# A change to a kernel

A Trainium2 kernel in Tile. Each change is traced through the code before it is run; then its result is given, and at the end why.

## The inputs

From the reference program:

~~~python
D_MODEL = 1024
BATCH = 1
SEQ = 256
DEPTH = 1
N_MEM = 256
D_FF = 2816
NORM_EPS = 1e-6
NEG_INF = -1e30
FORCE_SCORE = 1e4
NSA_HEADS = 8
NSA_GROUPS = 2
NSA_HPG = NSA_HEADS // NSA_GROUPS
NSA_HEAD_DIM = 64
CMP_BLOCK = 32
CMP_STRIDE = 16
CMP_HIDDEN = 256
SEL_BLOCK = 64
SEL_TOPK = 16
WINDOW = 512
WIN_QBLOCK = 128
SEL_QCHUNK = 16
REL_BUCKETS = 32
REL_MAX_DIST = 128
DN_HEADS = 4
DN_HEAD_DIM = 128
DN_CONV = 4
DN_CHUNK = 64
X_HEADS = 4
X_HEAD_DIM = 128
N_BRANCH = 3
NSA_Q = NSA_HEADS * NSA_HEAD_DIM
NSA_KV = NSA_GROUPS * NSA_HEAD_DIM
DN_W = DN_HEADS * DN_HEAD_DIM
X_W = X_HEADS * X_HEAD_DIM
IN_SPLITS = (NSA_Q, 6 * NSA_KV, 3 * NSA_HEADS, 3 * DN_W, DN_HEADS, DN_HEADS, DN_W, X_W)
IN_WIDTH = NSA_Q + 6 * NSA_KV + 3 * NSA_HEADS + 3 * DN_W + 2 * DN_HEADS + DN_W + X_W
DEPTH_2 = 2
D_CONV = D_MODEL // 2
D_POOL = D_MODEL // 2
CONV_K = 31
POOL_WINDOWS = (2, 4, 8, 16)
N_POOL_GROUPS = len(POOL_WINDOWS)
POOL_GROUP = D_POOL // N_POOL_GROUPS
N_BRANCHES = 2
def setup_inputs(seed=0):
    out = dict(first_inputs(seed))
    for name, value in second_inputs(seed + 1).items():
        if name != "x":
            out[name + "_2"] = value
    return out
def setup_inputs(seed=0):
    import zlib
    import numpy as np
    out = dict(_drawn_inputs(seed))
    spreads = {}
    factors = {'ffn1_pre_norm': 2.872,
     'ffn1_post_norm': 4.124,
     'cmp_pos_k': 8.0,
     'dn_out_norm': 3.703,
     'mem_norm': 8.0,
     'mix_post_norm': 4.019,
     'ffn2_pre_norm': 4.852,
     'ffn2_post_norm': 6.469,
     'mixer_norm_g_2': 5.493,
     'b_ada_2': 3.068,
     'conv_b_2': 8.0,
     'conv_ln_g_2': 8.0,
     'conv_ln_b_2': 8.0,
     'b_conv_out_2': 8.0,
     'pool_scale_2': 3.626,
     'ffn_norm_g_2': 3.329,
     'b_router_group_2': 8.0,
     'b_router_expert_2': 8.0}
    for name, (base, spread) in spreads.items():
        noise = np.random.default_rng([zlib.crc32(name.encode()), seed]).standard_normal(out[name].shape)
        drawn = base * np.exp(spread * noise) if base else spread * noise
        out[name] = jnp.asarray(drawn.astype(out[name].dtype))
    for name, factor in factors.items():
        out[name] = (out[name] * factor).astype(out[name].dtype)
    return out
~~~

## The kernel

This version passes the check below. Parts that the changes do not touch are left out, as marked.

~~~python
import ml_dtypes
import numpy as np
from collections import deque
from contextlib import ExitStack
import concourse.bass as bass
import concourse.bacc as bacc
import concourse.tile as tile
from concourse import mybir
from concourse.bass_utils import run_bass_kernel_spmd
F32 = mybir.dt.float32
F32R = mybir.dt.float32r
BF16 = mybir.dt.bfloat16
AF = mybir.ActivationFunctionType
ALU = mybir.AluOpType
AX = mybir.AxisListType
PSUM = bass.MemoryType.PSUM
T = 256
KD = 8
EPS = 1e-6
def fm(v):
    return np.ascontiguousarray(np.asarray(v).reshape(-1, 128).T)
def blocks(w, order):
    w = np.asarray(w)
    kc, nc_ = w.shape[0] // 128, w.shape[1] // 128
    w4 = w.reshape(kc, 128, nc_, 128).transpose(0, 2, 1, 3)
    ks = [o[0] for o in order]
    ns = [o[1] for o in order]
    b = w4[ks, ns]
    return np.ascontiguousarray(b.reshape(-1, 16, 128, 128).transpose(0, 2, 1, 3).reshape(-1, 128, 2048))
def order_nk(kc, nc_):
    return [(k, n) for n in range(nc_) for k in range(kc)]
def order_kn(kc, nc_):
    return [(k, n) for k in range(kc) for n in range(nc_)]
class Packer:
    def __init__(self):
        self.parts = []
        self.off = {}
        self.width = 0
    def add(self, name, arr):
        arr = np.asarray(arr)
        arr = arr.reshape(arr.shape[0], -1)
        if arr.shape[0] < 128:
            arr = np.concatenate([arr, np.zeros((128 - arr.shape[0], arr.shape[1]), np.float32)], 0)
        self.off[name] = (self.width, arr.shape[1])
        self.parts.append(arr)
        self.width += arr.shape[1]
    def array(self):
        return np.ascontiguousarray(np.concatenate(self.parts, 1).astype(np.float32, copy=False))
def pack_ffn(w_gate, w_up, w_down):
    wg = np.asarray(w_gate)
    both = np.concatenate([wg, np.asarray(w_up)], 1)
    nh = wg.shape[1] // 128
    order = []
    for j in range(nh):
        order += [(k, j) for k in range(KD)] + [(k, nh + j) for k in range(KD)]
    return blocks(both, order), blocks(w_down, order_kn(nh, KD))
def bucket(dist):
    exact = 16
    d = np.maximum(dist, 1).astype(np.float32)
    lb = exact + (np.log(d / np.float32(exact)) / np.float32(np.log(128 / exact)) * np.float32(16)).astype(np.int32)
    return np.where(dist < exact, dist, np.minimum(lb, 31))
# ... lines 62 to 66 left out
    same = (i[:, None] // 64) == (i[None, :] // 64)
# ... lines 68 to 91 left out
DN_SCALE = 128 ** -0.5
CAP = 32
NE = 128 // CAP
MR = 9
YL = 1
ME = 4
SH = 6
GM = 15
RC = 2
GS = 16
PL = 2
LN = ()
LP = 0
WE = 0
OFF = {'ffn1': 2, 'ffn2': 2}
WA, WB, WL, WR = 20, 14, 14, 20
SM = 2
SG = 0
W_IN_DN = 1304
def pack(inp):
    I = {n: np.asarray(v) for n, v in inp.items()}
# ... lines 113 to 120 left out
    for f in ("ffn1", "ffn2"):
        d[f + "_gu"], d[f + "_dn"] = pack_ffn(I[f + "_w_gate"][0], I[f + "_w_up"][0], I[f + "_w_down"][0])
    d["xT"] = np.ascontiguousarray(I["x"][0].T.reshape(KD, 128, T).transpose(1, 0, 2))
    d["memT"] = np.ascontiguousarray(I["mem"][0].T.reshape(KD, 128, T).transpose(1, 0, 2))
    w = I["w_in"][0]
    cols = []
    dn = W_IN_DN
    for base_c in (dn + 512, dn, dn + 1024):
        cols.append(np.arange(base_c, base_c + 512))
    kv = lambda i, gg: np.arange(512 + i * 128 + gg * 64, 512 + i * 128 + gg * 64 + 64)
    for i in (0, 1):
        for gg in (0, 1):
            cols += [kv(i, gg), kv(i, gg)]
    for i in (2, 4):
        cols.append(np.arange(512 + i * 128, 512 + i * 128 + 128))
    for c in range(4):
        cols += [np.arange(c * 64, c * 64 + 64), np.arange((4 + c) * 64, (4 + c) * 64 + 64)]
    cols.append(np.arange(3360, 3872))
    cols.append(np.arange(2848, 3360))
    cols = np.concatenate(cols)
    wp = w[:, cols]
# ... lines 142 to 144 left out
    wt = w[:, tk]
    d["wtok"] = np.ascontiguousarray(wt.reshape(2, 4, 128, 288).transpose(0, 2, 1, 3).reshape(2, 128, 1152))
    mkv = I["w_mem_kv"][0]
    d["memk"] = blocks(mkv[:, 0:512], order_nk(KD, 4))
    d["memv"] = np.ascontiguousarray(mkv[:, 512:1024].reshape(2, 4, 128, 512).transpose(0, 2, 1, 3).reshape(2, 128, 2048))
    d["wbg"] = blocks(I["w_branch_gate"][0], order_nk(KD, 24))
    for n in ("nsa", "dn", "mem"):
# ... lines 152 to 157 left out
    for n in ("k", "v"):
        w1 = I[f"cmp_{n}_w1"][0]
        d["cw1" + n] = np.ascontiguousarray(w1.reshape(2, 8, 128, 256).transpose(0, 2, 1, 3).reshape(2, 128, 2048))
        w2 = I[f"cmp_{n}_w2"][0].reshape(2, 128, 64).transpose(1, 0, 2)
        if n == "k":
            w2 = np.concatenate([w2, w2], 2)
        mix.add("cw2" + n, w2)
        pos = I["cmp_pos_" + n][0].reshape(16, 2, 64)
        mix.add("pos" + n, pos.transpose(1, 2, 0).reshape(128, 16))
    mix.add("rel", np.concatenate([I["rel_bias"], np.full((1, 8), -1e30, np.float32)], 0))
    cw = I["dn_conv_w"][0]
    cw = np.concatenate([cw[:, 512:1024], cw[:, 0:512], cw[:, 1024:1536]], 1)
    mix.add("dnw", cw.reshape(4, 12, 128).transpose(2, 1, 0))
    mix.add("alog", np.broadcast_to(I["dn_a_log"][0], (128, 4)))
    mix.add("dtb", np.broadcast_to(I["dn_dt_bias"][0], (128, 4)))
    mix.add("dn_out_norm", I["dn_out_norm"][0].reshape(128, 1))
    l2 = g["l2"]
    i = np.arange(128)
# ... lines 176 to 180 left out
    ic = np.zeros((4, 16), np.float32)
    for gi, wd in enumerate((2, 4, 8, 16)):
        ic[gi] = 1.0 / np.minimum(np.arange(1, 17), wd)
    l2.add("icount", np.broadcast_to(ic, (128, 4, 16)))
    base.add("c", fm(I["c_2"][0]))
    for l in range(2):
# ... lines 187 to 189 left out
        for n in ("conv_b", "conv_ln_g", "conv_ln_b", "b_conv_out", "pool_scale"):
            l2.add(f"{n}{l}", fm(q(n)))
        l2.add(f"conv_w{l}", q("conv_w").reshape(31, 4, 128).transpose(2, 1, 0))
        l2.add(f"wr{l}", np.concatenate([q("w_router_group"), q("w_router_expert")], 1).reshape(KD, 128, 36).transpose(1, 0, 2))
        l2.add(f"br{l}", np.broadcast_to(np.concatenate([q("b_router_group"), q("b_router_expert")]), (128, 36)))
        wa = q("w_ada").reshape(KD, 128, 3, 4, 512).transpose(2, 0, 1, 3, 4)
        d[f"ada{l}"] = np.ascontiguousarray(wa.reshape(24, 128, 2048))
        w = q("w_in")
        o = np.concatenate([np.concatenate([np.arange(512 + c * 128, 640 + c * 128), np.arange(c * 128, c * 128 + 128)]) for c in range(4)]
                           + [np.arange(1024, 3584)])
        d[f"pin{l}"] = blocks(w[:, o], order_nk(KD, 28))
        d[f"pco{l}"] = blocks(q("w_conv_out"), order_nk(4, KD))
        pw = q("pool_w").reshape(4, 128, 2, 128).transpose(1, 0, 2, 3)
        d[f"ppw{l}"] = np.ascontiguousarray(pw.reshape(128, 1024))
        d[f"pout{l}"] = blocks(q("w_out"), order_nk(KD, KD))
        gu = np.concatenate([q("w_expert_gate"), q("w_expert_up")], 2)
        d[f"egu{l}"] = np.ascontiguousarray(gu.reshape(32, 2, 4, 128, 512).transpose(0, 1, 3, 2, 4).reshape(32, 2, 128, 2048))
        d[f"edn{l}"] = np.ascontiguousarray(q("w_expert_down").reshape(32, 2, 128, 1024).transpose(0, 2, 1, 3).reshape(32, 128, 2048))
    for n, p in g.items():
        d["c_" + n] = p.array() if n not in ("mixb", "l2b") else p.array().astype(ml_dtypes.bfloat16)
    return d, {n: p.off for n, p in g.items()}
class Split:
    def __init__(self, body, raw, hw, eng):
        self.b, self.raw, self.hw, self.eng = body, raw, hw, eng
        self.parts = [None, None]
    def __getitem__(self, i):
        if self.parts[i] is None:
            b, hw = self.b, self.hw
            hi = b.hl.tile([128, 1024], F32R, name="hi", tag="hi", bufs=b.nhl)
            lo = b.hl.tile([128, 1024], F32R, name="lo", tag="lo", bufs=b.nhl)
            src = self.raw[:, i * hw:(i + 1) * hw]
            b.nc.scalar.copy(hi[:, 0:hw], src)
            b.nsplit += 1
            eng = b.nc.gpsimd if b.share and b.nsplit % b.share == 0 else self.eng
            eng.tensor_tensor(lo[:, 0:hw], src, hi[:, 0:hw].bitcast(F32), ALU.subtract)
            self.parts[i] = (hi, lo)
        return self.parts[i]
class Sums:
    def __init__(self, body, n, name, preload=None, keepwarm=0):
        self.b, self.n, self.i, self.name, self.pre = body, n, 0, name, preload
        self.ss = body.psw([128, T], name=name)
        self.keepwarm = keepwarm
    def add(self, x):
        b = self.b
        sq = b.wk.tile([128, T], F32, name="sq", tag=b.sq[0], bufs=b.sq[1])
        b.nc.scalar.activation(sq, x, AF.Square)
        self.last = b.nc.tensor.matmul(self.ss, lhsT=b.C("ones"), rhs=sq, start=self.i == 0, stop=self.i == self.n - 1)
        self.i += 1
        if self.i == self.pre:
            b.preload(AF.Sqrt, sq)
    def step(self, k, x):
        self.add(x)
        if self.i == self.n:
            if self.keepwarm:
                self.b.warm(self.keepwarm, self.last)
            self.r = self.b.rsq(self.ss, 1024, self.name + "r")
class Body:
    def __init__(self, tc, a, off, es, ring=4, hl=3):
# ... lines 248 to 250 left out
        self.cp = es.enter_context(tc.tile_pool(name="const", bufs=1))
        self.ring = es.enter_context(tc.tile_pool(name="ring", bufs=ring))
# ... lines 253 to 256 left out
        self.keep = es.enter_context(tc.tile_pool(name="keep", bufs=1))
        self.dram = es.enter_context(tc.tile_pool(name="dram", bufs=1, space=bass.MemoryType.DRAM))
        self.tiles = {}
        self.load_consts("base", self.cp)
        self.x = self.keep.tile([128, KD, T], F32, name="x")
        for k in range(0, KD, 2):
            nc.sync.dma_start(self.x[:, k:k + 2, :], a["xT"][:, k:k + 2, :])
        zf = self.keep.tile([128, 1], F32, name="zf")
        nc.vector.memset(zf, 0.0)
        self.zr = self.keep.tile([128, 1], F32R, name="zr")
        nc.vector.tensor_copy(self.zr, zf)
    def load_consts(self, grp, pool):
        w = sum(x[1] for x in self.off[grp].values())
        t = pool.tile([128, w], self.a["c_" + grp].dtype, name="c_" + grp, bufs=1)
        self.nc.scalar.dma_start(t, self.a["c_" + grp])
        for n, (o, ww) in self.off[grp].items():
            self.tiles[n] = t[:, o:o + ww]
    def phase(self, name, es, n1=6, nw=4, sq=("sq", 2)):
        self.sq = sq
        self.wk = es.enter_context(self.tc.tile_pool(name=name, bufs=2, reuse_waits="tile"))
        self.ps = es.enter_context(self.tc.tile_pool(name=name + "ps", bufs=1, space=PSUM, reuse_waits="tile"))
        self.n1 = n1
        self.nw = nw
    def C(self, name, i=None, n=1):
        t = self.tiles[name]
        return t if i is None else t[:, i:i + n]
    S = C
    def load(self, ap, w=2048, queue=None):
        pool = self.seq.popleft()
        self.seq.append(pool)
        t = pool.tile([128, 2048], F32, name="raw", tag="raw")
        (queue or self.nc.sync).dma_start(t[:, 0:w], ap)
        return t
    def split(self, raw, w=2048, eng=None):
        return Split(self, raw, w // 2, eng or self.loeng)
    def early(self, ap):
        self.first = self.wslot(ap)
        self.first[0], self.first[1]
    def wslot(self, ap, eng=None):
        return self.split(self.load(ap), eng=eng)
    def mm3(self, out, w, b, x, k, start, stop):
        nc = self.nc
        hi, lo = w[b // 8]
        b = b % 8
        xh, xl = x
        wh, wl = hi[:, b * 128:(b + 1) * 128], lo[:, b * 128:(b + 1) * 128]
        nc.tensor.matmul(out, lhsT=wh, rhs=xh[:, k, :], start=start, stop=False)
        nc.tensor.matmul(out, lhsT=wh, rhs=xl[:, k, :], start=False, stop=False)
        nc.tensor.matmul(out, lhsT=wl, rhs=xh[:, k, :], start=False, stop=stop)
    def mm3t(self, out, w, k, n, x, tt, start, stop):
        nc = self.nc
        hi, lo = w
        xh, xl = x
        tk = slice(tt * 128, tt * 128 + 128)
        c = slice(k[1] * n, k[1] * n + n)
        k = k[0]
        nc.tensor.matmul(out, lhsT=xh[:, k, tk], rhs=hi[:, c], start=start, stop=False)
        nc.tensor.matmul(out, lhsT=xh[:, k, tk], rhs=lo[:, c], start=False, stop=False)
        nc.tensor.matmul(out, lhsT=xl[:, k, tk], rhs=hi[:, c], start=False, stop=stop)
    def psw(self, shape, name="w", dt=F32):
        return self.ps.tile(shape, dt, name=name, tag="w", bufs=self.nw)
    def xsplit(self, src, hi, lo):
        nc = self.nc
        nc.scalar.copy(hi, src)
        nc.vector.tensor_tensor(lo, src, hi.bitcast(F32), ALU.subtract)
    def rsq(self, ss_ps, n, name, eps="eps", pool=None):
        nc = self.nc
        s = self.t1([128, T], name + "s")
        r = (pool or self.keep).tile([128, T], F32, name=name, tag="rr", bufs=1)
        nc.scalar.activation(s, ss_ps, AF.Sqrt, bias=self.C(eps), scale=1.0 / n)
        nc.vector.reciprocal(r, s)
        return r
    def sumsq(self, chunks, name):
        st = Sums(self, len(chunks), name)
        for c in chunks:
            st.add(c)
        return st.ss
    def normed(self, x, gain, r):
        nc = self.nc
        uh = self.b1.tile([128, KD, T], F32R, name="uh", tag="uh")
        ul = self.b1.tile([128, KD, T], F32R, name="ul", tag="ul")
        for k in range(KD):
            u = self.t1([128, T], "u")
            nc.vector.scalar_tensor_tensor(u, x[:, k, :], self.S(gain, k), r, ALU.mult, ALU.mult)
            self.xsplit(u, uh[:, k, :], ul[:, k, :])
        return uh, ul
    def scaled(self, gain):
        nc = self.nc
        uh = self.b1.tile([128, KD, T], F32R, name="uh", tag="uh")
        ul = self.b1.tile([128, KD, T], F32R, name="ul", tag="ul")
        def step(k, x):
            nc.scalar.activation(uh[:, k, :], x, AF.Copy, scale=self.S(gain, k))
            nc.vector.scalar_tensor_tensor(ul[:, k, :], x, self.S(gain, k), uh[:, k, :].bitcast(F32), ALU.mult, ALU.subtract)
        return (uh, ul), step
    def postnorm(self, x, h, ss, gain, name, steps=()):
        nc = self.nc
        r = self.rsq(ss, 1024, name + "r")
        for k in range(KD):
            t = self.t1([128, T], "t")
            nc.vector.scalar_tensor_tensor(t, h[k], self.S(gain, k), r, ALU.mult, ALU.mult)
            (nc.vector if k % 3 == 2 else nc.gpsimd).tensor_tensor(x[:, k, :], t, x[:, k, :], ALU.add)
            for f in steps:
                f(k, x[:, k, :])
    def preload(self, func, dep):
        d = self.wk.tile([128, 1], F32, name="pre", tag="pre", bufs=2)
        self.nc.scalar.activation(d, dep[:, 0:1], func, scale=0.0, bias=self.C("eps"))
    def half(self, name):
        t = self.keep.tile([128, KD], F32, name="half_" + name)
        self.nc.vector.tensor_scalar(t, self.C(name), 0.5, None, ALU.mult)
        self.tiles["half_" + name] = t
        return "half_" + name
    def accs(self):
        return [self.ps.tile([128, 2, T], F32, name=f"acc{i}", tag=f"acc{i}") for i in range(4)]
    def warm(self, n, *after):
        with ExitStack() as es:
            for i in after:
                es.enter_context(self.tc.issue_after(i.ins))
            ps = self.psw([128, 512], "warm")
            for _ in range(n):
                self.nc.tensor.matmul(ps, lhsT=self.zr.to_broadcast([128, 128]), rhs=self.zr.to_broadcast([128, 512]), start=True, stop=True)
    def zero_banks(self, acc):
        for t in acc:
            self.zero(t.rearrange("p a b -> p (a b)"))
    def ffn(self, x, name, u, r, steps, side=None, extra=9):
        with ExitStack() as es:
            self.extra_ring(es, extra)
            self.phase(name, es)
            return self.ffn_body(x, name, u, r, steps, side)
    def ffn_body(self, x, name, u, r, steps, side, mid=None, gap=None):
        nc, a = self.nc, self.a
        self.psw([128, 512], "w")
        acc = self.accs()
        NH = a[name + "_gu"].shape[0]
# ... lines 390 to 394 left out
        def down(jj, acts, st=None):
# ... lines 396 to 409 left out
        for j in range(NH):
# ... lines 411 to 416 left out
            gr = self.wk.tile([128, 2, T], F32, name="gr", tag="gr", bufs=2)
# ... lines 418 to 422 left out
            ah = self.wk.tile([128, 1, T], F32R, name="ah", tag="ah", bufs=5)
            al = self.wk.tile([128, 1, T], F32R, name="al", tag="al", bufs=5)
# ... lines 425 to 439 left out
        for _ in side:
            pass
        self.share = 0
        st = Sums(self, KD, name + "qss", preload=2)
# ... lines 444 to 450 left out
    def dense(self, w, b0, x, out, kn=KD):
        for k in range(kn):
            self.mm3(out, w, b0 + k, x, k, k == 0, k == kn - 1)
    def mem_load(self, es):
        p = self.mp = es.enter_context(self.tc.tile_pool(name="memx", bufs=1, reuse_waits="tile"))
        self.memx = p.tile([128, KD, T], F32, name="memx")
        self.nc.sync.dma_start(self.memx, self.a["memT"])
    def mem_norm(self):
        nc = self.nc
        p, m = self.mp, self.memx
        r = self.rsq(self.sumsq([m[:, k, :] for k in range(KD)], "mss"), 1024, "mr", pool=p)
        mh = p.tile([128, KD, T], F32R, name="mh")
        ml = p.tile([128, KD, T], F32R, name="ml")
        for k in range(KD):
            u = self.t1([128, T], "u")
            nc.vector.scalar_tensor_tensor(u, m[:, k, :], self.C("mem_norm", k), r, ALU.mult, ALU.mult)
            self.xsplit(u, mh[:, k, :], ml[:, k, :])
        self.memn = (mh, ml)
    def mem_k(self):
        nc, a = self.nc, self.a
        self.mK = self.b1.tile([128, 4, T], F32, name="mK")
        self.mV = self.b1.tile([128, 2, 512], F32, name="mV")
        for sl in range(2):
            w = self.wslot(a["memk"][sl])
            for i in range(2):
                ps = self.psw([128, T], name="mk")
                self.dense(w, i * KD, self.memn, ps)
                nc.scalar.copy(self.mK[:, sl * 2 + i, :], ps)
    def mem_v(self):
        nc, a = self.nc, self.a
        ws = [self.wslot(a["memv"][sl]) for sl in range(2)]
        ps = [self.psw([128, 512], name="mv") for _ in range(2)]
        for k in range(KD):
            for tt in range(2):
                self.mm3t(ps[tt], ws[k // 4][(k % 4) // 2], (k, k % 2), 512, self.memn, tt, k == 0, k == KD - 1)
        for tt in range(2):
            nc.scalar.copy(self.mV[:, tt, :], ps[tt])
    def pc(self, shape, name, dt=F32):
        return self.ps.tile(shape, dt, name=name, tag="c", bufs=3)
    def e1(self, shape, name, dt=F32):
        return self.wk.tile(shape, dt, name=name, tag="e1", bufs=3)
    def pn(self, shape, name, dt=F32):
        return self.ps.tile(shape, dt, name=name, tag="n", bufs=2)
    def m4(self, shape, name, dt=F32):
        return self.wk.tile(shape, dt, name=name, tag="m4", bufs=6)
    def m2(self, shape, name, dt=F32):
        return self.wk.tile(shape, dt, name=name, tag="m2", bufs=4)
    def t4(self, shape, name, dt=F32):
        return self.wk.tile(shape, dt, name=name, tag="t4", bufs=self.n4)
    def t2(self, shape, name, dt=F32):
        return self.wk.tile(shape, dt, name=name, tag="t2", bufs=self.n2)
    def t1(self, shape, name, dt=F32):
        return self.wk.tile(shape, dt, name=name, tag="t1", bufs=self.n1)
    def tr(self, out, in_, ident=None):
        n = in_.shape[0]
        return self.nc.tensor.transpose(out, in_, self.C("ident")[0:n, 0:n])
    def mixer(self, x, r, steps, dbg=None):
        with ExitStack() as es:
            self.phase("mixer", es, nw=3, sq=("g1", 2))
            self.load_consts("mix", self.wk)
            self.load_consts("mixb", self.wk)
            self.n4, self.n2, self.n1 = 8, 7, 3
            self.mixer_body(x, r, steps, dbg)
    def mixer_body(self, x, r, steps, dbg):
        nc, a, C = self.nc, self.a, self.C
        u = self.normed(x, "mix_pre_norm", r)
        uh, ul = u
        wk = self.wk
        def small(shape, name):
            return wk.tile(shape, F32, name=name, bufs=1)
        ws = [self.split(self.load(a["wtok"][s], 1152), 1152) for s in range(2)]
        V = small([128, 2, 256], "V")
        gab = small([128, 2, 32], "gab")
        ps = [self.psw([128, 288], name="tok") for _ in range(2)]
# ... lines 525 to 533 left out
        sg = small([128, 2, 28], "sgate")
# ... lines 535 to 563 left out
        def wchunk(ci, name):
            sl = ci // 2
            if sl not in wslots:
                wslots[sl] = self.wslot(win[sl])
            ps = self.psw([128, T], name=name)
            self.dense(wslots[sl], (ci % 2) * KD, u, ps)
            return ps
# ... lines 571 to 589 left out
        nc.scalar.activation(r8, ss, AF.Sqrt, bias=C("eps4")[0:8, :], scale=1.0)
# ... lines 591 to 625 left out
        XT, X, MT = [None] * 2, [None] * 2, [None] * 2
        for tt in range(2):
# ... lines 628 to 647 left out
            ET = self.t2([128, 4, 128], "ET")
            nc.scalar.activation(ET, pd, AF.Exp)
            EI = self.t2([128, 4, 128], "EI")
# ... lines 651 to 675 left out
        for s in (2, 4, 8, 16, 32):
            for tt in range(2):
# ... lines 678 to 680 left out
                Y = self.t2([128, 4, 128], "Y")
# ... lines 682 to 738 left out
        dr = self.dram.tile([8, 384], F32, name="reld")
        nc.scalar.dma_start(dr, relr)
        Tb = [self.m4([128, 4, 256], "Tb") for _ in range(2)]
        for h2 in range(4):
            G = self.m2([128, 2, 256], "G")
# ... lines 744 to 751 left out
        for vi, n in enumerate("kv"):
            F = self.m2([128, 16, 32], "F")
# ... lines 754 to 830 left out
        for c in range(4):
            po = self.pn([128, T], "po")
            for tt in range(2):
# ... lines 834 to 852 left out
                mx = self.wk.tile([128, 2, 2], F32, name="mx", tag="mx", bufs=3)
                sm = self.wk.tile([128, 2, 2], F32, name="sm", tag="sm", bufs=3)
# ... lines 855 to 867 left out
                PT = []
# ... lines 869 to 893 left out
        for h in range(4):
            ps = wchunk(22 + h, "mq")
            qm = self.wk.tile([128, T], F32, name="qm", tag="qm", bufs=3)
# ... lines 897 to 900 left out
            mx = self.wk.tile([128, 2], F32, name="mmx", tag="mmx", bufs=2)
            sm = self.wk.tile([128, 2], F32, name="msm", tag="msm", bufs=2)
            nc.vector.tensor_reduce(mx, pl, AX.X, ALU.max, negate=True)
            nc.vector.tensor_scalar(mx, mx, DN_SCALE, None, ALU.mult)
            P = self.m2([128, 2, 256], "Pm")
# ... lines 906 to 914 left out
            PT = self.m2([128, 2, 256], "PTm")
# ... lines 916 to 928 left out
        ro = self.t1([4, T], "ro")
        nc.scalar.activation(ro, pso, AF.Sqrt, bias=C("eps")[0:4, :], scale=1.0 / 128)
        nc.vector.reciprocal(ro, ro)
        for h in range(4):
            ps = wchunk(26 + h, "zc")
            t = self.wk.tile([128, T], F32, name="zt", tag="g1", bufs=2)
# ... lines 935 to 949 left out
        def gates(bi):
            G = [self.wk.tile([128, 4, T], F32, name="G", tag="G", bufs=4) for _ in range(2)]
            for c2 in range(4):
                w = self.wslot(a["wbg"][bi * 4 + c2])
                for i in range(2):
                    ps = self.psw([128, T], name="bg")
                    self.dense(w, i * KD, u, ps)
                    nc.scalar.activation(G[c2 // 2][:, (c2 % 2) * 2 + i, :], ps, AF.Tanh, scale=0.5)
            return G
        def branch(n, G, xs):
            for sl in range(2):
                wb = self.wslot(a["wb_" + n][sl])
                for i in range(4):
                    ps = self.psw([128, T], name="br")
                    self.dense(wb, i * 4, xs, ps, 4)
                    t = G[sl][:, i, :]
                    nc.vector.scalar_tensor_tensor(t, t, 1.0, ps, ALU.add, ALU.mult)
                    yield sl, i, t
        G0 = gates(0)
        G2 = gates(2)
        for _ in branch("nsa", G0, (nh, nl)):
# ... lines 971 to 986 left out
        st = Sums(self, KD, "mqss", preload=2)
# ... lines 988 to 1001 left out
    def ada(self, l):
        nc, a, C = self.nc, self.a, self.C
        ca = self.keep.tile([128, KD], F32, name=f"ca{l}")
        nc.scalar.activation(ca, C("c"), AF.Silu)
        mod = self.keep.tile([128, 48], F32, name=f"mod{l}")
        for r in range(3):
            acc = self.wk.tile([128, 2048], F32, name="adaacc", tag="adaacc", bufs=1)
# ... lines 1009 to 1021 left out
            row = self.wk.tile([128, 512], F32, name="row", tag="row", bufs=1)
# ... lines 1023 to 1027 left out
            if r == 2:
                nc.vector.tensor_tensor(mod, mod, C(f"b_ada{l}"), ALU.add)
                A = self.keep.tile([128, 16], F32, name=f"modA{l}")
# ... lines 1031 to 1034 left out
    def extra_ring(self, es, n, name="ringx"):
        p = es.enter_context(self.tc.tile_pool(name=name, bufs=n, reuse_waits="tile"))
        self.seq.extend([p] * n)
        def drop():
            self.seq = deque(q for q in self.seq if q is not p)
        es.callback(drop)
        return p
    def mixer2(self, x, l, r, dbg=None):
        with ExitStack() as es:
            self.soon = es.enter_context(self.tc.tile_pool(name=f"l{l}early", bufs=2, reuse_waits="tile"))
            self.phase(f"l{l}mix", es, n1=4, nw=3)
            self.hl = self.wk
            self.loeng = self.nc.gpsimd
            self.mixer2_body(x, l, r, dbg)
            self.loeng = self.nc.vector
    def x4(self, shape, name):
        return self.ps.tile(shape, F32, name=name, tag="x4", bufs=4)
    def mixer2_body(self, x, l, r, dbg):
        nc, a, C, wk = self.nc, self.a, self.C, self.wk
        uh = self.lay.tile([128, KD, T], F32R, name="uh", tag="uh", bufs=1)
        ul = wk.tile([128, KD, T], F32R, name="ul", tag="ul", bufs=1)
        u = (uh, ul)
        slots = {}
        def slot(i):
            if i not in slots:
                slots[i] = self.split(self.pre.pop(i, None) or self.load(a[f"pin{l}"][i]))
            return slots[i]
        def chunk(ci, name, alloc=self.psw):
            slot(ci // 2)
            ps = alloc([128, T], name)
            self.dense(slots[ci // 2], (ci % 2) * KD, u, ps)
            return ps
# ... lines 1067 to 1077 left out
        vp = self.soon.tile([128, 4, 30 + T], F32, name="vp", tag="vp", bufs=1)
        nc.gpsimd.memset(vp[:, :, 0:30], 0.0)
        acc = self.soon.tile([128, 4, T], F32, name="cacc", tag="cacc", bufs=1)
        b2 = self.t1([128, 4], "b2")
        nc.vector.tensor_scalar(b2, C(f"conv_b{l}"), 2.0, None, ALU.mult)
        mu = self.ps.tile([128, T], F32, name="mu", tag="pl")
        def conv():
            for c in range(4):
                nc.vector.tensor_scalar(acc[:, c, :], vp[:, c, 0:T], C(f"conv_w{l}", c * 31), b2[:, c:c + 1], ALU.mult, ALU.add)
                for i in range(1, 31):
                    nc.vector.scalar_tensor_tensor(acc[:, c, :], vp[:, c, i:i + T], C(f"conv_w{l}", c * 31 + i), acc[:, c, :], ALU.mult, ALU.add)
                    if i % 7 == 0:
                        yield
# ... lines 1091 to 1099 left out
        def mean():
            for _ in cv:
                pass
            for c in range(4):
                nc.tensor.matmul(mu, lhsT=C("ones"), rhs=acc[:, c, :], start=c == 0, stop=c == 3)
        def spread():
            ss = self.psw([128, T], "vss")
            for c in range(4):
                nc.vector.scalar_tensor_tensor(acc[:, c, :], mu, -1.0 / 512, acc[:, c, :], ALU.mult, ALU.add)
                sq = wk.tile([128, T], F32, name="sq", tag="sq", bufs=2)
                nc.scalar.activation(sq, acc[:, c, :], AF.Square)
                nc.tensor.matmul(ss, lhsT=C("ones"), rhs=sq, start=c == 0, stop=c == 3)
            return ss
        for ci in range(16):
# ... lines 1114 to 1118 left out
            t = self.soon.tile([128, T], F32, name="gt", tag="gt", bufs=16)
# ... lines 1120 to 1131 left out
        ch = self.soon.tile([128, 4, T], F32R, name="ch", tag="vp", bufs=1)
        cl = self.soon.tile([128, 4, T], F32R, name="cl", bufs=1)
        def norm():
            if PL & 1:
                self.preload(AF.Sqrt, t)
            r = self.rsq(ss, 512, "lr", "eps4")
            if PL & 2:
                self.preload(AF.Silu, r)
            for c in range(4):
                nc.vector.scalar_tensor_tensor(acc[:, c, :], acc[:, c, :], C(f"conv_ln_g{l}", c), r, ALU.mult, ALU.mult)
                nc.scalar.activation(acc[:, c, :], acc[:, c, :], AF.Silu, bias=C(f"conv_ln_b{l}", c))
                self.xsplit(acc[:, c, :], ch[:, c, :], cl[:, c, :])
                if c in LN:
                    yield
        plh = [self.soon.tile([128, T], F32R, name="plh", tag="plh", bufs=4) for _ in range(4)]
        pll = [self.soon.tile([128, T], F32R, name="pll", tag="pll", bufs=4) for _ in range(4)]
# ... lines 1148 to 1151 left out
        for g in (3, 2, 1, 0):
            ps = chunk(8 + g, "pool")
            up = wk.tile([128, 16 + T], F32, name="up", tag="up", bufs=2)
# ... lines 1155 to 1164 left out
            for j in range(g + 1):
                n = wk.tile([128, 16 + T], F32, name="sp", tag="sp", bufs=2)
# ... lines 1167 to 1176 left out
        mh = self.lay.tile([128, KD, T], F32R, name="mh", tag="uh", bufs=1)
        ml = wk.tile([128, KD, T], F32R, name="ml", tag="ul", bufs=1)
# ... lines 1179 to 1196 left out
        rp = self.ps.tile([128, 2, 36], F32, name="rp", tag="pl")
        self.zero(rp.rearrange("p a b -> p (a b)"))
        xt = [[self.x4([128, 4, 128], "xt") for _ in range(2)] for _ in range(2)]
        s4 = self.lay.tile([128, 2, 3], F32, name="s4")
        def sums(n):
            q, c = {3: (0, slice(0, 512)), 6: (1, slice(0, 384)), 7: (2, slice(384, 512))}[n]
            for tt in range(2):
                j = self.psw([128, 512], "sqx")[:, c]
                nc.scalar.activation(j, xt[tt][n // 4].rearrange("p a b -> p (a b)")[:, c], AF.Square, accum_out=s4[:, tt, q:q + 1])
            if q == 0:
                self.preload(AF.Sqrt, j)
        def route(n):
            for tt in range(2):
                tk = slice(tt * 128, tt * 128 + 128)
                turned = self.tr(xt[tt][n // 4][:, n % 4, :], x[:, n, tk])
            for tt in range(2):
                tk = slice(tt * 128, tt * 128 + 128)
                routed = nc.tensor.matmul(rp[:, tt, :], lhsT=x[:, n, tk], rhs=self.wra[:, n * 36:n * 36 + 36], start=False, stop=n == KD - 1 and tt == 1)
            self.routed = turned, routed
            if n in (3, 6, 7):
                sums(n)
# ... lines 1218 to 1229 left out
    def router_consts(self, l):
        nc, C = self.nc, self.C
        self.wra = C(f"wr{l}")
        ps = self.psw([128, 36], "crow")
        for k in range(KD):
            nc.tensor.matmul(ps, lhsT=C(f"mod{l}", 24 + k).to_broadcast([128, 128]), rhs=self.wra[:, k * 36:k * 36 + 36],
                             start=k == 0, stop=k == KD - 1)
        self.crow = self.lay.tile([128, 36], F32, name="crow")
        nc.vector.tensor_tensor(self.crow, ps, C(f"br{l}"), ALU.add)
        w = self.wra.rearrange("p (k n) -> p k n", n=36)
        nc.vector.tensor_tensor(w, w, C(f"modA{l}", 8, 8).unsqueeze(2).to_broadcast([128, KD, 36]), ALU.mult)
    def router(self, rp, xt, s4, l):
        nc, C = self.nc, self.C
        self.uid = 0
        def sm(shape, name=None, dt=F32):
            self.uid += 1
            return self.lay.tile(shape, dt, name=name or f"r{self.uid}")
        def b(v, n):
            return v.unsqueeze(len(v.shape)).to_broadcast(list(v.shape) + [n])
        r = sm([128, 2])
        nc.vector.tensor_reduce(r, s4, AX.X, ALU.add)
        nc.scalar.activation(r, r, AF.Sqrt, bias=C("eps"), scale=1.0 / 1024)
# ... lines 1252 to 1255 left out
        xn = self.lay.tile([128, 2, 1024], F32, name="xn", tag="uh", bufs=1)
# ... lines 1257 to 1277 left out
        def groups():
            gm = sm([128, 2])
            nc.vector.tensor_reduce(gm, gl, AX.X, ALU.max)
            yield
            ohg = yield from first(gl, gm, 4)
            yield
            dg, eg, pg = sm([128, 2, 4]), sm([128, 2, 4]), sm([128, 2])
            nc.vector.tensor_tensor(dg, gl, b(gm, 4), ALU.subtract)
            nc.scalar.activation(eg, dg, AF.Exp)
            return ohg, eg, pg
# ... lines 1288 to 1302 left out
        def run(name, g):
            done[name] = yield from g
# ... lines 1305 to 1320 left out
        def rest():
# ... lines 1322 to 1341 left out
            self.cmi = self.lay.tile([128, 1], mybir.dt.int32, name="cmi")
# ... lines 1343 to 1345 left out
    def zero(self, ap):
        self.nc.tensor.matmul(ap, lhsT=self.zr.to_broadcast([128, 128]), rhs=self.zr.to_broadcast([128, ap.shape[1]]), start=True, stop=False)
    def onehots(self, p):
        S = [self.lay.tile([128, NE, CAP], F32, name="S", tag="S", bufs=4) for _ in range(2)]
        for tt in range(2):
            self.nc.vector.tensor_tensor(S[tt], self.pos[:, tt, NE * p:NE * p + NE].unsqueeze(2).to_broadcast([128, NE, CAP]),
                                         self.C("iota1").unsqueeze(1).to_broadcast([128, NE, CAP]), ALU.is_equal)
        return S
    def moe(self, x, l, nxt, st):
        with ExitStack() as es:
            base = list(self.seq)
            m = [self.extra_ring(es, n, f"ringm{n}") for n in (ME, MR - ME)]
            o = list(self.seq)[len(base):]
            self.seq = deque(base[:-4] + o[:ME] + base[-4:] + o[ME:])
            self.mring = m
            self.phase(f"l{l}moe", es, n1=3, sq=("t1", 3))
            return self.moe_body(x, l, nxt, st)
    def moe_body(self, x, l, nxt, st):
        nc, a, C, wk = self.nc, self.a, self.C, self.wk
        pos = self.pos
        sh = C(f"mod{l}")[:, 24:32]
        def gather(p):
            S = self.onehots(p) if p else self.S0
            X = []
            for q in range(4):
                ps = self.psw([128, 2, 128], "ga")
                Xq = wk.tile([128, 2, 128], F32, name="Xe", tag="Xe", bufs=4)
                for i in range(2):
                    n = 2 * q + i
                    d = slice(n * 128, n * 128 + 128)
                    for tt in range(2):
                        nc.tensor.matmul(ps[:, i, :], lhsT=self.xn[tt][:, d], rhs=S[tt], start=tt == 0, stop=tt == 1)
# ... lines 1378 to 1380 left out
                    else:
                        nc.vector.tensor_scalar(Xq[:, i, :], ps[:, i, :], A, s, ALU.mult, ALU.add)
                X.append(Xq)
            return [t.rearrange("p e c -> p (e c)") for t in S], X
        def up(p):
            S, X = gather(p)
            ws = [[None, None] for _ in range(NE)]
            for hf in range(2):
                for e in range(NE):
                    ws[e][hf] = self.load(a[f"egu{l}"][NE * p + e, hf])
            pg_ = self.psw([128, 512], "gu")
            for k in range(KD):
                for e in range(NE):
                    nc.tensor.matmul(pg_[e * CAP:e * CAP + CAP], lhsT=X[k // 2][:, k % 2, e * CAP:e * CAP + CAP],
                                     rhs=ws[e][k // 4][:, (k % 4) * 512:(k % 4) * 512 + 512], start=k == 0, stop=k == KD - 1)
            if p == 0:
                self.route_rest()
            pt = self.psw([128, 256 + NE], "sT")
            for tt in range(2):
                self.tr(pt[:, tt * 128:tt * 128 + 128], S[tt])
            for tt in range(2):
                nc.tensor.matmul(pt[:, 256:256 + NE], lhsT=S[tt], rhs=self.cov[:, tt, NE * p:NE * p + NE], start=tt == 0, stop=tt == 1)
            ST = wk.tile([128, T], F32R, name="ST", tag="ST", bufs=2)
            nc.scalar.copy(ST, pt[:, 0:256])
            cw = wk.tile([128, 1], F32, name="cw", tag="cw", bufs=3)
            for e in range(NE):
                nc.vector.tensor_copy(cw[e * CAP:e * CAP + CAP], pt[e * CAP:e * CAP + CAP, 256 + e:257 + e])
            sg = self.t1([128, T], "sg")
            nc.scalar.activation(sg, pg_[:, 0:256], AF.Silu)
            ac = self.t1([128, T], "ac")
            nc.vector.tensor_tensor(ac, sg, pg_[:, 256:512], ALU.mult)
            return ST, cw, ac
        def dn(p, ST, cw, ac):
            wd = [self.load(a[f"edn{l}"][NE * p + e]) for e in range(NE)]
            pt = self.psw([128, 2, 128], "aT")
            for kk in range(2):
                self.tr(pt[:, kk, :], ac[:, kk * 128:kk * 128 + 128])
            aT = self.t1([128, 2, 128], "aT")
            nc.vector.tensor_copy(aT, pt)
            yy = []
            for hf in range(2):
                ps = self.psw([128, 512], "y")
                for kk in range(2):
                    for e in range(NE):
                        nc.tensor.matmul(ps[e * CAP:e * CAP + CAP], lhsT=aT[:, kk, e * CAP:e * CAP + CAP],
                                         rhs=wd[e][:, kk * 1024 + hf * 512:kk * 1024 + hf * 512 + 512], start=kk == 0, stop=kk == 1)
                yh = wk.tile([128, 512], F32R, name="yh", tag="yh", bufs=2)
                yl = wk.tile([128, 512], F32R, name="yl", tag="yl", bufs=YL)
                nc.scalar.activation(yh, ps, AF.Copy, scale=cw)
                nc.vector.scalar_tensor_tensor(yl, ps, cw, yh.bitcast(F32), ALU.mult, ALU.subtract)
                yy.append((yh, yl))
            return ST, yy
        def scat(p, ST, yy):
            for n in range(KD):
                o = acc[n // 2][:, n % 2, :]
                yh, yl = yy[n // 4]
                c = slice((n % 4) * 128, (n % 4) * 128 + 128)
                nc.tensor.matmul(o, lhsT=yh[:, c], rhs=ST, start=False, stop=False)
                nc.tensor.matmul(o, lhsT=yl[:, c], rhs=ST, start=False, stop=p == NP - 1 and n % 2 == 1)
        NP = 32 // NE
        q = None
        for p in range(NP):
            r1 = up(p)
            if p == 0:
                acc = self.accs()
                for t in acc:
                    self.zero(t.rearrange("p a b -> p (a b)"))
            if q is not None:
                scat(p - 1, *dn(p - 1, *q))
            q = r1
        last = dn(NP - 1, *q)
        m = [q for q in self.seq if q in self.mring]
# ... lines 1453 to 1458 left out
        scat(NP - 1, *last)
        st = self.sums("lss", keepwarm=WL if nxt is not None else 0)
        for n in range(KD):
            nc.vector.scalar_tensor_tensor(x[:, n, :], acc[n // 2][:, n % 2, :], C(f"mod{l}", 40 + n), x[:, n, :], ALU.mult, ALU.add)
            st.step(n, x[:, n, :])
        return st.r
    def sums(self, name, keepwarm=0):
        return Sums(self, KD, name, keepwarm=keepwarm)
    def overflow(self, x, l):
        nc, a, C, wk = self.nc, self.a, self.C, self.wk
        rv = nc.values_load(self.cmi[0:1, 0:1], min_val=0, max_val=512)
        with self.tc.If(rv > CAP):
            h = self.mring[0].tile([128, 2048], F32, name="raw", tag="raw").rearrange("p (n t) -> p n t", n=KD)
            for n in range(KD):
                ps = self.psw([128, T], "ovt")
                for tt in range(2):
                    d = slice(n * 128, n * 128 + 128)
                    self.tr(ps[:, tt * 128:tt * 128 + 128], self.xn[tt][:, d])
                nc.vector.tensor_scalar(h[:, n, :], ps, C(f"modA{l}", 8 + n), C(f"mod{l}", 24 + n), ALU.mult, ALU.add)
            ov = wk.tile([128, 2, 32], F32, name="ov", bufs=1)
            nc.vector.tensor_scalar(ov, self.pos, CAP + 0.5, None, ALU.is_gt)
            nc.vector.tensor_tensor(ov, ov, self.cov, ALU.mult)
            for e in range(32):
                wg = [self.load(a[f"egu{l}"][e, hf], queue=nc.gpsimd) for hf in range(2)]
                wd = self.load(a[f"edn{l}"][e], queue=nc.gpsimd)
                pr_ = self.psw([128, T], "ovr")
                for tt in range(2):
                    nc.tensor.matmul(pr_[:, tt * 128:tt * 128 + 128], lhsT=ov[:, tt, e:e + 1].to_broadcast([128, 128]),
                                     rhs=C("ident"), start=True, stop=True)
                ro = self.t1([128, T], "ovrow")
                nc.vector.tensor_copy(ro, pr_)
                at = []
                for j in range(2):
                    pu = self.psw([128, 2, T], "ovu")
                    for gu in range(2):
                        for k in range(KD):
                            c0 = (k % 4) * 512 + gu * 256 + j * 128
                            nc.tensor.matmul(pu[:, gu, :], lhsT=wg[k // 4][:, c0:c0 + 128], rhs=h[:, k, :], start=k == 0, stop=k == KD - 1)
                    sg = self.t1([128, T], "ovs")
                    nc.scalar.activation(sg, pu[:, 0, :], AF.Silu)
                    nc.vector.tensor_tensor(sg, sg, ro, ALU.mult)
                    ac = wk.tile([128, 512], F32, name="ova", tag="yh", bufs=2)[:, 0:T]
                    nc.vector.tensor_tensor(ac, sg, pu[:, 1, :], ALU.mult)
                    at.append(ac)
                for n in range(KD):
                    py = self.psw([128, T], "ovy")
                    for j in range(2):
                        nc.tensor.matmul(py, lhsT=wd[:, j * 1024 + n * 128:j * 1024 + n * 128 + 128], rhs=at[j], start=j == 0, stop=j == 1)
                    nc.vector.scalar_tensor_tensor(x[:, n, :], py, C(f"mod{l}", 40 + n), x[:, n, :], ALU.mult, ALU.add)
    def final(self, x, r, out):
        nc, C = self.nc, self.C
        with ExitStack() as es:
            self.phase("final", es)
            for k in range(KD):
                o = self.t1([128, T], "fo")
                nc.vector.scalar_tensor_tensor(o, x[:, k, :], C("final", k), r, ALU.mult, ALU.mult)
                nc.sync.dma_start(out[:, k, :], o)
    def layers(self, x, r, ls=(0, 1), extra=9):
        with ExitStack() as es:
            p = es.enter_context(self.tc.tile_pool(name="l2c", bufs=1, reuse_waits="tile"))
# ... lines 1519 to 1522 left out
            def prefetch(l, n):
                for i in range(n):
                    self.pre[i] = self.load(self.a[f"pin{l}"][i])
            for l in ls:
                with ExitStack() as e2:
                    self.lay = e2.enter_context(self.tc.tile_pool(name=f"lay{l}", bufs=1, reuse_waits="tile"))
# ... lines 1529 to 1531 left out
def body(tc, a, off, out):
    nc = tc.nc
    with ExitStack() as es:
        B = Body(tc, a, off, es)
        x = B.x
        def to_ffn(name):
            B.u, f = B.scaled(name + "_pre_norm")
            B.st = B.sums(name + "p")
            return f, B.st.step
        def to_next():
            B.st = B.sums("nss", keepwarm=WB)
            return (B.st.step,)
        with ExitStack() as e1:
            B.b1 = e1.enter_context(tc.tile_pool(name="b1", bufs=1))
            B.hl = e1.enter_context(tc.tile_pool(name="hl", bufs=1))
# ... lines 1547 to 1560 left out
def kernel(**inputs):
# ... lines 1562 to 1564 left out
    for n, arr in d.items():
        arrays[f"in_{n}_dram"] = arr
        aps[n] = nc.dram_tensor(f"in_{n}_dram", arr.shape, mybir.dt.from_np(arr.dtype), kind="ExternalInput").ap()
    out = nc.dram_tensor("out_0_dram", (128, KD, T), F32, kind="ExternalOutput").ap()
# ... lines 1569 to 1574 left out
~~~

## The check

Each version is built for the chip and then run in the instruction-level simulator with its race detector on. The run must end, and the outputs must be finite and agree with the reference within bounds. A version can fail by a data race, a semaphore race, a deadlock, NaN or inf, wrong values, a read of memory that it has not written, or a refusal by the build. The simulator fills memory that was never written with NaN and refuses most reads of bytes that still belong to an earlier tile. Tile gives a tile its slot at its first write; tiles of one tag take their slots in the order in which the code first writes them, while other ready work may be reordered; a deadlock over slots is found when the kernel is built.

## Change 1, to the kernel above

~~~diff
--- before.py
+++ after.py
@@ -93,7 +93,8 @@
 CAP = 32
 NE = 128 // CAP
 MR = 9
-YL = 1
+YL = 2
+YH = 4
 ME = 4
 SH = 6
 GM = 15
@@ -204,7 +205,7 @@
         d[f"pout{l}"] = blocks(q("w_out"), order_nk(KD, KD))
         gu = np.concatenate([q("w_expert_gate"), q("w_expert_up")], 2)
         d[f"egu{l}"] = np.ascontiguousarray(gu.reshape(32, 2, 4, 128, 512).transpose(0, 1, 3, 2, 4).reshape(32, 2, 128, 2048))
-        d[f"edn{l}"] = np.ascontiguousarray(q("w_expert_down").reshape(32, 2, 128, 1024).transpose(0, 2, 1, 3).reshape(32, 128, 2048))
+        d[f"edn{l}"] = np.ascontiguousarray(q("w_expert_down").reshape(8, 4, 2, 128, 4, 256).transpose(0, 4, 3, 1, 2, 5).reshape(8, 4, 128, 2048))
     for n, p in g.items():
         d["c_" + n] = p.array() if n not in ("mixb", "l2b") else p.array().astype(ml_dtypes.bfloat16)
     return d, {n: p.off for n, p in g.items()}
@@ -1411,32 +1412,36 @@
             nc.vector.tensor_tensor(ac, sg, pg_[:, 256:512], ALU.mult)
             return ST, cw, ac
         def dn(p, ST, cw, ac):
-            wd = [self.load(a[f"edn{l}"][NE * p + e]) for e in range(NE)]
+            wd = [self.load(a[f"edn{l}"][p, q]) for q in range(4)]
             pt = self.psw([128, 2, 128], "aT")
             for kk in range(2):
                 self.tr(pt[:, kk, :], ac[:, kk * 128:kk * 128 + 128])
             aT = self.t1([128, 2, 128], "aT")
             nc.vector.tensor_copy(aT, pt)
-            yy = []
-            for hf in range(2):
-                ps = self.psw([128, 512], "y")
+            yield
+            for q in range(4):
+                ps = self.psw([128, 256], "y")
                 for kk in range(2):
                     for e in range(NE):
+                        c = (e * 2 + kk) * 256
                         nc.tensor.matmul(ps[e * CAP:e * CAP + CAP], lhsT=aT[:, kk, e * CAP:e * CAP + CAP],
-                                         rhs=wd[e][:, kk * 1024 + hf * 512:kk * 1024 + hf * 512 + 512], start=kk == 0, stop=kk == 1)
-                yh = wk.tile([128, 512], F32R, name="yh", tag="yh", bufs=2)
-                yl = wk.tile([128, 512], F32R, name="yl", tag="yl", bufs=YL)
+                                         rhs=wd[q][:, c:c + 256], start=kk == 0, stop=kk == 1)
+                yh = wk.tile([128, 256], F32R, name="yh", tag="yh", bufs=YH)
+                yl = wk.tile([128, 256], F32R, name="yl", tag="yl", bufs=YL)
                 nc.scalar.activation(yh, ps, AF.Copy, scale=cw)
                 nc.vector.scalar_tensor_tensor(yl, ps, cw, yh.bitcast(F32), ALU.mult, ALU.subtract)
-                yy.append((yh, yl))
-            return ST, yy
-        def scat(p, ST, yy):
-            for n in range(KD):
-                o = acc[n // 2][:, n % 2, :]
-                yh, yl = yy[n // 4]
-                c = slice((n % 4) * 128, (n % 4) * 128 + 128)
+                if q > 0:
+                    scat(p, q - 1, ST, *prev)
+                    yield q - 1
+                prev = yh, yl
+            scat(p, 3, ST, *prev)
+            yield 3
+        def scat(p, q, ST, yh, yl):
+            for i in range(2):
+                o = acc[q][:, i, :]
+                c = slice(i * 128, i * 128 + 128)
                 nc.tensor.matmul(o, lhsT=yh[:, c], rhs=ST, start=False, stop=False)
-                nc.tensor.matmul(o, lhsT=yl[:, c], rhs=ST, start=False, stop=p == NP - 1 and n % 2 == 1)
+                nc.tensor.matmul(o, lhsT=yl[:, c], rhs=ST, start=False, stop=p == NP - 1 and i == 1)
         NP = 32 // NE
         q = None
         for p in range(NP):
@@ -1446,9 +1451,12 @@
                 for t in acc:
                     self.zero(t.rearrange("p a b -> p (a b)"))
             if q is not None:
-                scat(p - 1, *dn(p - 1, *q))
+                for _ in dn(p - 1, *q):
+                    pass
             q = r1
+        self.preload(AF.Sqrt, q[2])
         last = dn(NP - 1, *q)
+        next(last)
         m = [q for q in self.seq if q in self.mring]
         self.seq = deque(q for q in self.seq if q not in self.mring)
         if nxt is not None:
@@ -1456,11 +1464,11 @@
         rest, self.seq = self.seq, deque(q for q in m if q is self.mring[1])
         self.overflow(x, l)
         self.seq = rest
-        scat(NP - 1, *last)
         st = self.sums("lss", keepwarm=WL if nxt is not None else 0)
-        for n in range(KD):
-            nc.vector.scalar_tensor_tensor(x[:, n, :], acc[n // 2][:, n % 2, :], C(f"mod{l}", 40 + n), x[:, n, :], ALU.mult, ALU.add)
-            st.step(n, x[:, n, :])
+        for q in last:
+            for n in (2 * q, 2 * q + 1):
+                nc.vector.scalar_tensor_tensor(x[:, n, :], acc[q][:, n % 2, :], C(f"mod{l}", 40 + n), x[:, n, :], ALU.mult, ALU.add)
+                st.step(n, x[:, n, :])
         return st.r
     def sums(self, name, keepwarm=0):
         return Sums(self, KD, name, keepwarm=keepwarm)
@@ -1480,7 +1488,8 @@
             nc.vector.tensor_tensor(ov, ov, self.cov, ALU.mult)
             for e in range(32):
                 wg = [self.load(a[f"egu{l}"][e, hf], queue=nc.gpsimd) for hf in range(2)]
-                wd = self.load(a[f"edn{l}"][e], queue=nc.gpsimd)
+                c = e % 4 * 512
+                wd = self.load(a[f"edn{l}"][e // 4, :, :, c:c + 512].rearrange("q d c -> d q c"), queue=nc.gpsimd)
                 pr_ = self.psw([128, T], "ovr")
                 for tt in range(2):
                     nc.tensor.matmul(pr_[:, tt * 128:tt * 128 + 128], lhsT=ov[:, tt, e:e + 1].to_broadcast([128, 128]),
@@ -1497,13 +1506,13 @@
                     sg = self.t1([128, T], "ovs")
                     nc.scalar.activation(sg, pu[:, 0, :], AF.Silu)
                     nc.vector.tensor_tensor(sg, sg, ro, ALU.mult)
-                    ac = wk.tile([128, 512], F32, name="ova", tag="yh", bufs=2)[:, 0:T]
+                    ac = wk.tile([128, T], F32, name="ova", tag="yh", bufs=YH)
                     nc.vector.tensor_tensor(ac, sg, pu[:, 1, :], ALU.mult)
                     at.append(ac)
                 for n in range(KD):
                     py = self.psw([128, T], "ovy")
                     for j in range(2):
-                        nc.tensor.matmul(py, lhsT=wd[:, j * 1024 + n * 128:j * 1024 + n * 128 + 128], rhs=at[j], start=j == 0, stop=j == 1)
+                        nc.tensor.matmul(py, lhsT=wd[:, n // 2 * 512 + j * 256 + n % 2 * 128:][:, 0:128], rhs=at[j], start=j == 0, stop=j == 1)
                     nc.vector.scalar_tensor_tensor(x[:, n, :], py, C(f"mod{l}", 40 + n), x[:, n, :], ALU.mult, ALU.add)
     def final(self, x, r, out):
         nc, C = self.nc, self.C
~~~

### Trace

1. The hunks, in order.
- Constants: `YL` goes 1 to 2, and `YH = 4` is new.
- `pack`: `edn{l}` becomes shape (8, 4, 128, 2048), from `reshape(8, 4, 2, 128, 4, 256).transpose(0, 4, 3, 1, 2, 5)`.
- `dn`: becomes a generator. It loads `[p, q]`, uses four PSUM tiles `"y"` [128, 256] of tag `w`, and `yh`/`yl` become [128, 256]. `scat` works per quarter on `acc[q]`.
- Loop: `dn` is drained. `preload(AF.Sqrt, q[2])` and `next(last)` are new.
- Tail: the last group's down matmuls and scatters now come after `overflow`, interleaved with the `x` update.
- `overflow`: `wd` is loaded from a 3-D slice with `rearrange("q d c -> d q c")`, `ova` becomes [128, T] with `bufs=YH`, and the `lhsT` column is new.

2. Packing. The axes of the reshape are (p, e, kk, d, q, c): expert 4p+e, hidden row kk·128+d, output column q·256+c. The transpose gives (p, q, d, e, kk, c), so the free column is e·512 + kk·256 + c. `dn` uses `c = (e * 2 + kk) * 256`: e=0, kk=0 gives 0; e=1, kk=1 gives 768; e=3, kk=1 gives 1792 to 2048. These match the packed layout. `a["edn"][p, q]` is [128, 2048], the shape of `t[:, 0:2048]`.

3. Down matmuls. For each q, `ps` is 1 KiB per partition, padded to a bank. Expert e writes partitions 32e to 32e+31, one quadrant each. `start=kk == 0` is set once per quadrant. The Trainium skill, "PSUM — Partial Sum Buffer", states that a first matmul clears bits only in the quadrants it writes and that groups in different quadrants of a bank are independent. So e=1's start leaves e=0's bits set, and kk=1 accumulates. `lhsT` is [128, 32] fp32 and `rhs` is [128, 256] fp32; N=256 fits in a bank.

4. Scatter indices. `yh` of quarter q holds output columns 256q to 256q+255, which are chunks n=2q and 2q+1. `scat` writes `acc[q][:, i, :]` from columns `i*128`, the same place as the old `acc[n // 2][:, n % 2, :]`. The order of calls is q=0 none, q=1 scat 0, q=2 scat 1, q=3 scat 2, then `scat(p, 3, ...)`. Each quarter is scattered once. `prev` is bound at q=0 before its first use at q=1. `stop` is set on the last matmul of each bank, at p=7, i=1. `scat` is defined after `dn` but before any call.

5. Slots for `yl` (2) and `yh` (4). Does `yl` of q=2 wait on a reader that comes later? It reuses the slot of q=0, whose reader `scat(p, 0)` is written in trip q=1, before it. `yl` of q=3 needs q=1's slot, freed by scat 1 in trip q=2. At most two are live. `yh` needs two of its four slots. Bytes per partition: the old total was 2·2 KiB + 2 KiB = 6 KiB, and the new one is 4·1 + 2·1 = 6 KiB. All `yh`-tag tiles now carry `bufs=YH` and 1 KiB, `ova` included, since T=256.

6. Generator protocol. `next(last)` runs up to the bare `yield`, covering the four loads, the transposes and `aT`. `for q in last` then receives 0, 1, 2, 3, each after that bank's final scat. The read of `acc[q]` on VectorE follows the last writes to its own bank while TensorE writes another bank, and Tile orders same-tile accesses.

7. New suspicion: tiles that now stay live across the `If` block, which is scheduled as one unit. Before the change, in code order, `aT`, `wd`, `cw` and the `"y"` tiles were consumed before `overflow`, and `yh`/`yl`/`ST` after it. Now `aT` (tag `t1`), four `wd` ring tiles, `cw` and `ST` cross it.
- `moe` sets `n1=3`, so `t1` has three slots and `aT` holds one. `ac` is read by the transposes and by `preload`, all before the block, so it is released.
- Inside the block, per expert: `ro`, then `sg` (j=0), then `sg` (j=1). `ro` is live until the second `sg * ro`. `sg` j=0 is last read by `ac = sg * pu[:, 1, :]`, written before `sg` j=1 is first written. So `ro` and one `sg` are live together, and with `aT` that makes 3 of 3.
- Expert e+1's `ro` needs a slot freed by readers of expert e that are already written. No cycle forms, although the margin is zero.

8. Ring slots in the block. `self.seq` is limited to `mring[1]`, which has MR − ME = 5 slots. Each expert needs `wg`×2 and `wd`, and `h` takes one slot of `mring[0]` (4 slots) for the whole block. The question is where the four live `wd` sit.
- The deque is `base[:-4] + o[:4] + base[-4:] + o[4:]`, rotated once per load. `moe` makes 8·8 + 8·4 = 96 loads, as before, and the last four are these `wd`.
- With length L = len(base)+9, they sit at positions 92 to 95 mod L. For L=13 that is 1 to 4, three of them in `mring[0]`, which leaves one slot for `h`. For L=22 it is 4 to 7, in the base.
- The block needs both `wg` together, and they are freed by the `pu` matmuls before `wd` is read, so two free slots would carry it. All four `wd` in `mring[0]`, or four in `mring[1]`, would block.
- `len(base)` and the prefetch under `if nxt is not None` are in left-out lines of `__init__`, `layers` and `moe_body`, so this cannot be settled.

9. PSUM tag `w` (4 slots). `pt` "aT" is released by the copy before the block, so no `w` tile crosses it. After the block, `ss` of `"lss"` holds one slot until the end, `"y"` tiles rotate through the others, and `warm` takes one at the last step, when all four `"y"` tiles have their readers written. With four `acc` banks the total stays 8. In the tail, `sq` uses `t1`: `aT` is live through q=3's matmuls and each `sq` is freed by its own matmul.

10. The overflow load. The source `[e // 4, :, :, c:c + 512]` rearranged is [128, 4, 512], with the last dim contiguous (2 KiB runs). It is on the DRAM side and stays in bounds: e=31 gives p=7, c=1536 to 2048. The destination is `t[:, 0:2048]`, 2-D. Both sides hold 128·2048 elements in the same order, with tile column q·512 + kk·256 + cc. Whether the builder accepts access patterns of different rank, the Trainium skill does not say. Earlier calls to `load` pass 2-D sources, so this form is new here. The block is built even when it does not run.

11. The overflow `lhsT` column is `n // 2 * 512 + j * 256 + n % 2 * 128`. n=0, j=0 gives 0; n=3, j=1 gives 896 (q=1, kk=1, second half); n=7, j=1 gives 1920 to 2048. These agree with step 10. The `c` set before the load is not reused, because the inner loop uses `c0`.

12. `preload(AF.Sqrt, q[2])` reads `ac[:, 0:1]`, written in `up(7)`, with `scale=0.0` and bias `eps`, and writes a small `pre` tile that nobody reads. With finite `ac` the result is sqrt(eps). In code order its ScalarE neighbours are the Copy activations of `dn(6)` before it and the Silu in the `If` body after it. The x updates in the block and in the tail are both additive and ordered on `x`.

13. Weighing. All indices, accumulation flags and slot counts that are printed close. No fault is certain. The possible ones, in order, are a build refusal of the 3-D-to-2-D DMA in `overflow`, and a slot deadlock from `wd` and `aT` crossing the `If`. The riskiest new access is `aT` held across the block, which is closed by `n1=3` together with `sg` j=0 being released before `sg` j=1 is written. The forecast is a pass.

Verdict before the run: it passes the check (chance of passing: 62 in 100).

### Result

The version deadlocked.

~~~text
DeadlockException: Deadlock detected!
Tile ovrow_12498 (needed by I-12452, BassTileConditionalBlock from kernel.py::1478) is waiting for a slot of tag 't1' of pool 'l0moe' (bufs=3); only 1 of that tag's slots is held (by aT_12424), but this control-flow block can't start until as many are free as its body uses.
Tile raw_15963 (needed by I-15964, InstDMACopy from kernel.py::289) is waiting for a slot of tag 'raw' (without tag= or offset=, a tile's tag is its name) of pool 'ringx' (bufs=9); all of that tag's slots are held by raw_12413, raw_12428, raw_12430, raw_12432, raw_12434, raw_12436, raw_15723, raw_15804, raw_15882.
Tile raw_16041 (needed by I-16042, InstDMACopy from kernel.py::289) is waiting for a slot of tag 'raw' (without tag= or offset=, a tile's tag is its name) of pool 'ring' (bufs=4); all of that tag's slots are held by raw_12415, raw_12417, raw_12419, raw_12426.
If the tiles on a line above must be live at the same time, raise bufs= for their tag or give some of them another tag.
  line 1578, in kernel: with tile.TileContext(nc) as tc:
~~~

## Trying a fix

Line 1 of the message: the `If` block cannot start until all three `t1` slots of `l0moe` are free, and `aT_12424` holds one. The body's `ro` and `sg` tiles rotate through all three. `next(last)` writes `aT` before the block, but its readers write the `"y"` tiles after it. Those have tag `w`, whose block tiles come first in code order, so neither side can move. The generator's bare `yield` with `next(last)` set this off. Lines 2 and 3, `ringx` and `ring`, likely follow: the `wd` tiles wait on the same matmuls. `aT` needs a slot outside the block's tags. `Xe` has the same shape and four slots, and the block never uses it, so this takes no space.

~~~diff
--- before.py
+++ after.py
@@ -1417,5 +1417,5 @@
             for kk in range(2):
                 self.tr(pt[:, kk, :], ac[:, kk * 128:kk * 128 + 128])
-            aT = self.t1([128, 2, 128], "aT")
+            aT = wk.tile([128, 2, 128], F32, name="aT", tag="Xe", bufs=4)
             nc.vector.tensor_copy(aT, pt)
             yield
~~~

With `aT` in `Xe`, no `t1` tile stays live into the block. Each `aT` takes a slot freed by gate/up matmuls already written, and gives it back before the next group's gather needs all four. The space total stays the same. The remaining risks are a `wd` tile in a ring that the block uses, which layer 1 could place differently, and a fault in the new tail that this deadlock hid. Both look small. Chance of passing: 85 in 100.

The patched version passed the check.

The run confirms that moving `aT` off `t1` cures the fault, and that lines 2 and 3 of the message followed from it; the patched version was not run on a chip. Given up is some freedom: a later `gather` may wait for the down matmuls that read `aT`. A tag of its own would avoid that for more space.

## Why change 1 failed

The deciding rule comes from the message: a control-flow block "can't start until as many are free as its body uses". Two free slots were too few, although the body's own peak is two live `t1` tiles. In the passing kernel the same `self.t1` lines stood in `overflow`, but `dn` was an ordinary function, so the matmuls that read `aT` and the `"y"` tiles came before the block in code order.

On a chip. The build stops while the instructions are being ordered, so no program exists and nothing reaches a chip.

The trace in hindsight. Step 7 closed the point wrongly with "No cycle forms". Its count, "with `aT` that makes 3 of 3", is right only as a peak of live tiles. It assumed that an `If` can start while its slots become free tile by tile, as in straight-line code, although it had itself noted that the block "is scheduled as one unit". The printed code showed three `self.t1` allocations per expert against `n1=3`. A zero margin resting on an unchecked allocation rule should have stayed open. Step 8's "two free slots would carry it" counts the ring slots by the same peak, so it lacks support too.

Step 13 repeated the closure and ranked the 3-D load above the deadlock. The patched version keeps that load and the `wd` tiles crossing the block, so neither was a fault for the check.

To carry over. When a change moves a tile's readers to after a `tc.If`, list the tags that the block's body allocates from and check that none has a slot held across the block by readers that cannot be issued before it, unless the free slots cover all that the body rotates through, not only its peak of live tiles.
